# A change to a kernel

A Trainium2 kernel in raw Bass for eight cores. Each change is traced through the code before it is run; then its result is given, and at the end why.

## The inputs

From the reference program:

~~~python
D_MODEL = 1024
BATCH = 4
SEQ = 4096
DEPTH = 1
CHUNK = 64
Q_BLOCK = 128
N_HEADS = 8
HEAD_DIM = 64
V_DIM = 2 * HEAD_DIM
QK_WIDTH = N_HEADS * 2 * HEAD_DIM
ATTN_WIDTH = N_HEADS * V_DIM
CONV_CH = D_MODEL
CONV_WIDTH = 31
D_FF = 4 * D_MODEL
ROPE_THETA = 10000.0
LN_EPS = 1e-5
DEEPNORM_ALPHA = (2.0 * DEPTH) ** 0.25
DEEPNORM_BETA = (8.0 * DEPTH) ** -0.25
SPLIT_SIZES = (QK_WIDTH, QK_WIDTH, ATTN_WIDTH, 2 * CONV_CH, 2 * D_MODEL)
SPLIT_POINTS = tuple(int(v) for v in np.cumsum(SPLIT_SIZES)[:-1])
def setup_inputs(seed: int = 0) -> dict:
    key = jax.random.key(seed)
    ks = jax.random.split(key, 32)
    L, D = DEPTH, D_MODEL
    f32 = jnp.float32
    def nrm(k, shape, scale):
        return jax.random.normal(k, shape, f32) * scale
    x = jax.random.normal(ks[0], (BATCH, SEQ, D), f32)
    offset = jax.random.randint(ks[1], (BATCH, 1), 0, 1024, dtype=jnp.int32)
    positions = (offset + jnp.arange(SEQ, dtype=jnp.int32)[None, :]).astype(jnp.int32)
    s_in = D ** -0.5
    w_q = nrm(ks[2], (L, D, QK_WIDTH), s_in)
    w_k = nrm(ks[3], (L, D, QK_WIDTH), s_in)
    w_v = nrm(ks[4], (L, D, ATTN_WIDTH), s_in * DEEPNORM_BETA)
    w_glu = nrm(ks[5], (L, D, 2 * CONV_CH), s_in)
    w_gate = nrm(ks[6], (L, D, 2 * D), s_in)
    w_in = jnp.concatenate([w_q, w_k, w_v, w_glu, w_gate], axis=-1)
    return {
        "x": x,
        "positions": positions,
        "w_in": w_in,
        "b_glu": nrm(ks[7], (L, 2 * CONV_CH), 0.02),
        "b_gate": nrm(ks[8], (L, 2 * D), 0.02),
        "lambda_q1": nrm(ks[9], (L, HEAD_DIM), 0.1),
        "lambda_k1": nrm(ks[10], (L, HEAD_DIM), 0.1),
        "lambda_q2": nrm(ks[11], (L, HEAD_DIM), 0.1),
        "lambda_k2": nrm(ks[12], (L, HEAD_DIM), 0.1),
        "subln_g": 1.0 + nrm(ks[13], (L, V_DIM), 0.02),
        "dw_kernel": nrm(ks[14], (L, CONV_WIDTH, CONV_CH), CONV_WIDTH ** -0.5),
        "dw_bias": nrm(ks[15], (L, CONV_CH), 0.02),
        "conv_ln_g": 1.0 + nrm(ks[16], (L, CONV_CH), 0.02),
        "conv_ln_b": nrm(ks[17], (L, CONV_CH), 0.02),
        "w_pw2": nrm(ks[18], (L, CONV_CH, D), CONV_CH ** -0.5 * DEEPNORM_BETA),
        "b_pw2": nrm(ks[19], (L, D), 0.02),
        "w_out": nrm(ks[20], (L, D, D), D ** -0.5 * DEEPNORM_BETA),
        "ln1_g": 1.0 + nrm(ks[21], (L, D), 0.02),
        "ln1_b": nrm(ks[22], (L, D), 0.02),
        "w_ff1": nrm(ks[23], (L, D, D_FF), D ** -0.5),
        "w_ff2": nrm(ks[24], (L, D_FF, D), D_FF ** -0.5 * DEEPNORM_BETA),
        "ln2_g": 1.0 + nrm(ks[25], (L, D), 0.02),
        "ln2_b": nrm(ks[26], (L, D), 0.02),
    }
~~~

## The kernel

This version passes the check below. Parts that the changes do not touch are left out, as marked.

~~~python
import math
import numpy as np
from contextlib import ExitStack
import concourse.bass as bass
import concourse.mybir as mybir
from concourse.bass_utils import run_bass_kernel_spmd
F32 = mybir.dt.float32
BF16 = mybir.dt.bfloat16
I32 = mybir.dt.int32
AF = mybir.ActivationFunctionType
ALU = mybir.AluOpType
AX = mybir.AxisListType
D = 1024
KC = 8
SEQ = 4096
NB = 32
NO = 16
H = 8
TOK = 2048
LN_EPS = 1e-5
ALPHA = 2.0 ** 0.25
LAM_INIT = 0.8 - 0.6 * math.exp(0.0)
NPV = 120
NCB = 408
BIG = 2.0 ** 127
NPR = 4480
PI = math.pi
NRB = 4
NA = 4
NT = 3
NG = 4
NP = 5
NW = 5
class Chain:
    def __init__(self, eng, sem):
        self.eng, self.sem, self.n = eng, sem, 0
    def mark(self, ins):
        ins.then_inc(self.sem, 1)
        self.n += 1
    def hold(self):
        self.eng.wait_ge(self.sem, self.n)
class Batch:
    def __init__(self, h, j, slots, first, last, n):
        self.h, self.j, self.slots = h, j, slots
        self.first, self.last = first, last
        self.n = n
        self.buf = n % 2
        self.jj = h * NO + j
def make_batches():
    heads, n = [], 0
    for h in range(H):
        out = []
        for j in range(NO):
            cuts = [list(range(s, min(s + 4, 2 * j + 2))) for s in range(0, 2 * j + 2, 4)]
            for i, slots in enumerate(cuts):
                out.append(Batch(h, j, slots, i == 0, i == len(cuts) - 1, n))
                n += 1
        heads.append(out)
    return heads
class Unit:
    def __init__(self, u, kind, h, i, index):
        self.u, self.kind, self.h, self.i, self.index = u, kind, h, i, index
        self.bank = 6 + u % 2
class Slot:
    def __init__(self, b):
        self.b, self.pieces = b, []
    def done(self, kind):
        return [u for u, half in self.pieces if half and u.kind == kind]
# ... lines 69 to 93 left out
def declare(nc, es):
# ... lines 95 to 117 left out
    k.P8 = es.enter_context(nc.psum_tensor("P8", [128, 8, 512], F32))
    class Region:
        def __init__(self, base):
            self.at = base
        def put(self, name, shape, dtype):
            size = int(np.prod(shape[1:])) * (2 if dtype == BF16 else 4)
            t = nc.alloc_sbuf_tensor_at(name, shape, dtype, offset=self.at)
            self.at += (size + 31) // 32 * 32
            return t
        def several(self, n, name, shape, dtype):
            return [self.put("%s%d" % (name, i), shape, dtype) for i in range(n)]
# ... lines 129 to 217 left out
    r = Region(xn_at)
    k.pr = r.put("pr", [128, 4096], F32)
    k.W = r.several(3, "W", [128, 8, 512], BF16)
    assert r.at <= stage
# ... lines 222 to 225 left out
    r = Region(ra_at)
    k.xo = r.several(2, "xo", [128, D], F32)
    assert r.at <= kq_at
    r = Region(late)
# ... lines 230 to 232 left out
    r = Region(kq_at)
    k.h1 = [r.put("h1_0", [128, 4, D], F32)]
    k.h1b = [r.put("h1b0", [128, D], BF16)]
    assert r.at <= late
    r = Region(pt_end)
    k.h1.append(r.put("h1_1", [128, 4, D], F32))
    k.h1b.append(r.put("h1b1", [128, D], BF16))
    k.h1T = r.put("h1T", [128, KC, 512], BF16)
    k.bst = r.several(2, "bst", [128, 2, 6], F32)
    k.bmv = r.several(2, "bmv", [128, 4], F32)
    k.s = {name: nc.alloc_semaphore(name) for name in (
# ... lines 244 to 251 left out
        "s_gate s_sg s_merge "
        "s_mix s_res1 s_var s_std s_ln1 s_h1b s_ff1 s_relu s_hid s_ff2 s_res2 s_ln2 "
        "s_dve").split()}
    return k
def own_tokens(k, kk, tg):
    return k.xo_bf[:, kk, tg * 512:(tg + 1) * 512]
def phase_tokens(k, kk, hf, t):
    return k.xo_bf[:, kk, hf * 1024:(hf + 1) * 1024].rearrange("p (j q n) -> p q j n", q=8, n=16)[:, 4 * t:4 * t + 4]
def block_tokens(k, kk, tb):
    j = tb // 2
    if tb % 2:
        return k.xo_bf[:, kk, j * 128:(j + 1) * 128]
    return k.xn[j // 4][:, kk, (j % 4) * 128:(j % 4 + 1) * 128]
def step(u):
    return u // 4 % 2, 4 * (u // 8) + u % 4
def group_cut(k, e):
    return k.cq[e // 4 % 2][:, 4 * (e % 4):4 * (e % 4) + 4, :]
def by_block(half, tl):
    return half.rearrange("p (q j n) -> p j q n", q=8, n=16)[:, 4 * tl:4 * tl + 4]
def in_blocks(cols):
    return cols.rearrange("p (j q n) -> p j q n", q=8, n=16)
def raw_cut(k, n):
    tg, c = n // KC, n % KC
    return by_block(k.cm[:, c, tg // 2 * 1024:(tg // 2 + 1) * 1024], tg % 2)
def key_block(sl):
    return 3 * (sl // 2) + 2 * (sl % 2)
def program_sp(k):
# ... lines 279 to 284 left out
    def spread(u):
        hf, c = step(u)
        sp.wait_ge(s["s_us"], u + 1)
        rows = k.ud[hf, c * 128:(c + 1) * 128, :]
        sp.dma_start(out=rows, in_=k.ust[u % 2][:, :, :, :].rearrange("p q j n -> p (q j n)")
                     ).then_inc(s["d_ud%d" % (u % 2)], 16)
        sp.wait_ge(s["d_ud%d" % (u % 2)], 16 * (u // 2 + 1))
        if u >= 3:
            sp.wait_ge(s["s_conv"], 2 * (u - 2))
        sp.dma_start(out=k.U2[u % 3][:, :, :], in_=rows.rearrange("(g c) (q f) -> (c q) g f", c=16, q=8)
                     ).then_inc(s["d_u2%d" % (u % 3)], 16)
    def gather(m):
        hf, c = step(2 * m)
        rows = k.zd[hf, c * 128:(c + 2) * 128, :]
        sp.wait_ge(s["s_y"], 4 * (m + 1))
        sp.dma_start(out=rows.rearrange("(g c) (p f) -> (c p) g f", c=16, p=8), in_=k.cq[m % 2][:, :, :]
                     ).then_inc(s["d_zd"], 16)
        sp.wait_ge(s["d_zd"], 16 * (m + 1))
        if hf:
            sp.wait_ge(s["s_wm"], c + 2)
        sp.dma_start(out=k.cm[:, c:c + 2, hf * 1024:(hf + 1) * 1024],
                     in_=rows.rearrange("(c p) f -> p c f", p=128)).then_inc(s["d_cr"], 16)
# ... lines 307 to 312 left out
    def turn_kq(g):
        h = g // 4
        sp.wait_ge(s["s_qk"], 8 * (g + 1))
        if g == 4:
            sp.wait_ge(s["s_pw2"], 32)
        if h >= 2:
            sp.wait_ge(s["s_score"], k.batches_to[h - 1])
        sp.dma_start_transpose(out=k.KQ[h % 2][:, 12 * (g % 4):12 * (g % 4) + 12, :],
                               in_=k.kq[g % 2][:, :, :].rearrange("p a d -> p (a d)")).then_inc(s["d_kq%d" % (g % 2)], 16)
    def turn_att(h, lo, hi):
        sp.wait_ge(s["s_att16"], NO * h + hi)
        if h:
            sp.wait_ge(s["s_merge"], 4 * h)
        sp.dma_start_transpose(out=k.attT[:, lo * 128:hi * 128].rearrange("p (j t) -> p j t", t=128),
                               in_=k.att16[h % 2][:, lo:hi, :].rearrange("p j d -> p (j d)")
                               ).then_inc(s["d_att" if h < H - 1 else "d_at%d" % (lo // 4)], 16)
    def load_w(q):
        b = q % NW
        if q >= NW:
            tg, r = (q - NW) // 16, (q - NW) % 16
            if r < 8:
                sp.wait_ge(s["s_ff1"], 32 * tg + 4 * (r + 1))
            else:
                sp.wait_ge(s["s_ff2"], 8 * tg + r - 7)
        sp.dma_start(out=k.W[b][:, :, :].rearrange("p a n -> p (a n)"), in_=k.wfb[q % 16]).then_inc(s["d_w%d" % b], 16)
    def turn_h1(tb):
        sp.wait_ge(s["s_h1b"], tb + 1)
        if tb % 4 == 0 and tb:
            sp.wait_ge(s["s_ff1"], 8 * tb)
        sp.dma_start_transpose(out=k.h1T[:, :, (tb % 4) * 128:(tb % 4 + 1) * 128],
                               in_=k.h1b[tb % 2][:, :]).then_inc(s["d_h1T%d" % (tb % 2)], 16)
    for h in range(H):
        if h >= 2:
# ... lines 346 to 349 left out
    sp.wait_ge(s["s_rope"], NB * H)
    sp.dma_start(out=k.pr[:, :], in_=k.prow[0:1, 128:4224].broadcast_to([128, 4096])).then_inc(s["d_pr"], 16)
    sp.wait_ge(s["d_pre"], 256)
    for q in range(3):
        load_w(q)
    for tg in range(4):
# ... lines 356 to 359 left out
    for tb in range(4):
        turn_h1(tb)
    for tg in range(4):
# ... lines 363 to 367 left out
    for tbl in range(4):
        sp.wait_ge(s["d_y%d" % tbl], 64)
def load_wgl(k, u):
    if u >= NG:
        k.nc.gpsimd.wait_ge(k.s["s_glu"], 3 * (u + 1))
    k.nc.gpsimd.dma_start(out=k.wgl[u % NG][:, :, :].rearrange("p k n -> p (k n)"), in_=k.w_glu[u]
                          ).then_inc(k.s["d_wgl%d" % (u % NG)], 16)
def load_xt(k, tg):
    k.nc.gpsimd.dma_start(
        out=k.xo_bf[:, :, tg * 512:(tg + 1) * 512],
        in_=k.xoT[:, tg * 512:(tg + 1) * 512].rearrange("(k p) n -> p k n", p=128),
    ).then_inc(k.s["d_xt%d" % tg], 16)
def load_xh(k, hf):
    k.nc.gpsimd.dma_start(
        out=k.xh_bf[:, :, :], in_=k.xhT[:, hf * 256:(hf + 1) * 256].rearrange("(k p) n -> p k n", p=128),
    ).then_inc(k.s["d_xh"], 16)
def load_wqkv(k, h):
    hb = h % 2
    k.nc.gpsimd.dma_start(out=k.wqkv[hb][:, :, :].rearrange("p k n -> p (k n)"), in_=k.w_qkv[h]).then_inc(k.s["d_wqkv%d" % hb], 16)
def load_wg(k, h):
    k.nc.gpsimd.dma_start(out=k.wg[:, :, :].rearrange("p k n -> p (k n)"), in_=k.w_gate[h]).then_inc(k.s["d_wg"], 16)
def program_pool(k, units, slots):
# ... lines 390 to 407 left out
    def squares(e):
        cut = group_cut(k, e)
        po.wait_ge(s["s_y"], e + 1)
        if e >= 2:
            po.wait_ge(s["s_stat"], e - 1)
        po.tensor_tensor(out=k.ysq[e % 2][:, :, :], in0=cut, in1=cut, op=ALU.mult).then_inc(s["s_ysq"], 1)
    def center(n):
        tg, c = n // KC, n % KC
        po.wait_ge(s["d_cr"], 16 * (8 if tg // 2 else 6))
        po.wait_ge(s["s_bc"], 2 * (tg // 2) + 1)
        if n >= NT:
            po.wait_ge(s["s_z"], n - NT + 1)
        po.tensor_tensor(out=in_blocks(k.t1[n % NT][:, :]), in0=raw_cut(k, n), in1=by_block(k.bmean[:, :], tg % 2),
                         op=ALU.subtract).then_inc(s["s_t0"], 1)
# ... lines 422 to 462 left out
    def rope(u):
        p, tb, g = u.index, u.i, u.index // 8
        cs = slice(0, 4) if tb % 2 else slice(2, 4)
        RA = k.ra[p % NRB][:, :].rearrange("p (c t d) -> p c t d", c=4, t=2)
        RB = k.rb[p % NRB][:, :].rearrange("p (c t d) -> p c t d", c=4, t=2)
        lo = 3 * (tb % 8 // 2) + tb % 2
        hi = lo + 1 + tb % 2
        QK = k.kq[g % 2][:, lo:hi, :].rearrange("p a (c t d) -> p (a c) t d", c=2, t=2)
# ... lines 471 to 473 left out
        po.tensor_tensor(out=QK[:, :, 0, :], in0=RA[:, cs, 0, :], in1=RB[:, cs, 1, :], op=ALU.subtract)
        po.tensor_tensor(out=QK[:, :, 1, :], in0=RB[:, cs, 0, :], in1=RA[:, cs, 1, :], op=ALU.add).then_inc(s["s_qk"], 1)
    def root(b):
        rs = k.rs[b.jj % NA]
        po.wait_ge(s["s_nrm"], b.jj + 1)
        mark(po.tensor_scalar(out=rs[:, 1:2], in0=rs[:, 0:1], scalar1=1.0 / 128.0, scalar2=LN_EPS, op0=ALU.mult, op1=ALU.add))
        po.tensor_tensor(out=rs[:, 2:3], in0=rs[:, 1:2], in1=cst[:, 3:4], op=ALU.pow).then_inc(s["s_rs"], 1)
    own = Chain(po, s["s_pool"])
    def mark(ins):
        own.mark(ins)
        own.hold()
# ... lines 485 to 524 left out
    def load_xo(tb):
        if tb >= 2:
            po.wait_ge(s["s_res1"], 2 * (tb - 1))
        po.dma_start(out=k.xo[tb % 2][:, :], in_=k.xown[tb * 128:(tb + 1) * 128, :]).then_inc(s["d_xo%d" % (tb % 2)], 16)
    def store(tb):
        po.wait_ge(s["s_ln2"], tb + 1)
        po.dma_start(out=k.y[tb * 128:(tb + 1) * 128, :], in_=k.h1[tb // 4 % 2][:, tb % 4, :]).then_inc(s["d_y%d" % (tb % 4)], 16)
    po.wait_ge(s["s_qk"], NB * H)
    for tb in range(6):
        load_xo(tb)
    for tg in range(4):
        for tb in range(4 * tg + 6, min(4 * tg + 10, 16)):
            load_xo(tb)
        for tb in range(4 * tg, 4 * tg + 4):
            store(tb)
def program_pe(k, units, slots):
    pe, s, P8 = k.nc.tensor, k.s, k.P8
    def glu(u):
        hf, c = step(u)
        pe.wait_ge(s["d_wgl%d" % (c % NG)], 16 * (c // NG + 1))
        for t in range(3):
# ... lines 546 to 554 left out
            for part in range(2):
                for kk in range(KC):
                    rhs = k.xh_bf[:, kk, :] if t == 2 else phase_tokens(k, kk, hf, t)
                    bank = P8[:, 2 * part + g % 2, 0:n]
                    if t < 2:
                        bank = bank.rearrange("p (q j n) -> p q j n", q=4, n=16)
                    mm = pe.matmul(bank, k.wgl[c % NG][:, kk, part * 128:(part + 1) * 128], rhs,
                                   start=(kk == 0), stop=(kk == KC - 1))
            mm.then_inc(s["s_glu"], 1)
    def conv(u):
        hf, c = step(u)
        pe.wait_ge(s["s_wm"], c + 1)
        pe.wait_ge(s["d_u2%d" % (u % 3)], 16 * (u // 3 + 1))
        for b in range(2):
            if u >= 1:
                pe.wait_ge(s["s_y"], 2 * u - 1 + b)
            for gi in range(4):
                rows = k.U2[u % 3][:, 4 * b + gi, :].rearrange("p (j n) -> p j n", n=20)
                out = P8[:, 4 + b, gi * 128:(gi + 1) * 128].rearrange("p (j n) -> p j n", n=16)
                for m in range(5):
                    mm = pe.matmul(out, k.Wm[c % 4][:, 4 * b + gi, m, :], rows[:, :, 4 - m:20 - m], start=(m == 0),
                                   stop=(m == 4))
            mm.then_inc(s["s_conv"], 1)
    def stats(u):
        cols = slice(128 * step(u)[0], 128 * step(u)[0] + 128)
        for e in (2 * u, 2 * u + 1):
            cut = group_cut(k, e)
            pe.wait_ge(s["s_y"], e + 1)
            for gi in range(4):
                pe.matmul(P8[:, 6, cols], k.oneb[:, :], cut[:, gi, :], start=(e == 0 and gi == 0), stop=False,
                          skip_group_check=True)
            pe.wait_ge(s["s_ysq"], e + 1)
            for gi in range(4):
                mm = pe.matmul(P8[:, 7, cols], k.oneb[:, :], k.ysq[e % 2][:, gi, :], start=(e == 0 and gi == 0),
                               stop=False, skip_group_check=True)
            mm.then_inc(s["s_stat"], 1)
    def spread(hf):
        if hf == 0:
            pe.wait_ge(s["s_u"], 48)
        for i in range(2):
# ... lines 595 to 597 left out
            for q in range(8):
                for part in range(3):
                    mm = pe.matmul(P8[:, 2 * i + q // 4, q % 4 * 128:q % 4 * 128 + 128],
                                   k.first[:, q:q + 1].to_broadcast([128, 128]), k.parts[i][:, part, :],
                                   start=(q % 4 == 0 and part == 0), stop=False, skip_group_check=True)
            mm.then_inc(s["s_spread"], 1)
    def pw2(o):
        tg, dc = o // KC, o % KC
# ... lines 606 to 612 left out
        for c in range(KC):
            mm = pe.matmul(P8[:, o % 4, :], k.wpw[:, c, dc * 128:(dc + 1) * 128], k.zT[tg % 2][:, c, :],
                           start=(c == 0), stop=(c == KC - 1))
        mm.then_inc(s["s_pw2"], 1)
    for u in range(2 * KC):
        glu(u)
        if u >= 2:
            conv(u - 2)
        if u >= 3:
            stats(u - 3)
    conv(14)
    stats(13)
    conv(15)
    stats(14)
    spread(0)
    stats(15)
    pe.wait_ge(s["s_norm"], 2)
    def unit(u, half):
        if half == 0:
            if u.kind == "proj" and u.i == 0:
                pe.wait_ge(s["d_wqkv%d" % (u.h % 2)], 16 * (u.h // 2 + 1))
            if u.kind == "gate" and u.i == 0:
                pe.wait_ge(s["d_wg"], 16 * (u.h + 1))
            if u.u >= 2:
                before = units[u.u - 2]
                pe.wait_ge(s["s_rope" if before.kind == "proj" else "s_sg"], before.index + 1)
        for kk in range(4 * half, 4 * half + 4):
            if u.kind == "proj":
                c0 = 0 if u.i % 2 else 128
                mm = pe.matmul(P8[:, u.bank, c0:384], block_tokens(k, kk, u.i), k.wqkv[u.h % 2][:, kk, c0:384],
                               start=(kk == 0), stop=(kk == KC - 1))
            else:
                part = u.i % 2
                mm = pe.matmul(P8[:, u.bank, :], k.wg[:, kk, part * 128:(part + 1) * 128], own_tokens(k, kk, u.i // 2),
                               start=(kk == 0), stop=(kk == KC - 1))
        if half:
            mm.then_inc(s["s_proj" if u.kind == "proj" else "s_gate"], 1)
    turned = 0
    def scores(b):
        nonlocal turned
        g = 4 * b.h + (2 * b.j + 1) // 8
        while turned <= g:
            pe.wait_ge(s["d_kq%d" % (turned % 2)], 16 * (turned // 2 + 1))
            turned += 1
        if b.n >= 2:
            pe.wait_ge(s["s_exp"], b.n - 1)
        else:
            pe.wait_ge(s["s_cm2"], 32)
        KQ = k.KQ[b.h % 2]
        for c in range(2):
            for i, sl in enumerate(b.slots):
                mm = pe.matmul(P8[:, 2 * b.buf + c, i * 128:(i + 1) * 128], KQ[64 * c:64 * c + 64, key_block(sl), :],
                               KQ[64 * c:64 * c + 64, 3 * b.j + 1, :], start=True, stop=True)
        mm.then_inc(s["s_score"], 1)
    def values(b):
        pt = k.PT[b.n % NP]
        if b.last:
            pe.wait_ge(s["s_msk"], b.jj + 1)
        else:
            pe.wait_ge(s["s_exp"], b.n + 1)
        if b.first and b.jj >= 2:
            pe.wait_ge(s["s_nrm"], b.jj - 1)
        if b.first and b.j == 0:
            pe.wait_ge(s["s_rope"], NB * (b.h + 1))
            if b.h < 2:
                pe.wait_ge(s["s_ones"], b.h + 1)
        for c in range(2):
            for i, sl in enumerate(b.slots):
                mm = pe.matmul(P8[:, 4 + b.jj % 2, c * 129:(c + 1) * 129], pt[:, c, i * 128:(i + 1) * 128],
                               k.VX[b.h % 2][:, sl, 0:129], start=(b.first and c == 0 and i == 0), stop=False,
                               skip_group_check=True)
        mm.then_inc(s["s_pv"], 1)
    def mix(tg):
        if tg == 0:
            pe.wait_ge(s["d_wout"], 16)
            pe.wait_ge(s["s_merge"], 4 * (H - 1) + 1)
            pe.wait_ge(s["s_sg"], 8 * H)
        else:
            pe.wait_ge(s["s_merge"], 4 * H)
            if tg >= 2:
                pe.wait_ge(s["s_res2"], 8 * (tg - 1))
        for i in range(8):
            tb, hf = 4 * tg + i // 2, i % 2
            if i >= 4:
                pe.wait_ge(s["s_res1"], 8 * tg + i - 3)
            if tg == 0 and i == 2:
                pe.wait_ge(s["s_nrm"], H * NO)
            for c in range(KC):
                mm = pe.matmul(P8[:, 4 + (i + 2) % 4, :], k.cm[:, c, tb * 128:(tb + 1) * 128],
                               k.Wout[:, c, hf * 512:(hf + 1) * 512], start=(c == 0), stop=(c == KC - 1))
            mm.then_inc(s["s_mix"], 1)
    for u in units[:NB]:
        if u.i == 8:
            spread(1)
        if u.i % 8 == 0:
            pe.wait_ge(s["d_xn%d" % (u.i // 8)], 16)
        unit(u, 0)
        unit(u, 1)
    for o in range(32):
        pw2(o)
    scores(slots[0].b)
    scores(slots[1].b)
    for n in range(0, len(slots), 2):
        if n + 2 < len(slots):
            scores(slots[n + 2].b)
            scores(slots[n + 3].b)
        for u, half in slots[n].pieces + slots[n + 1].pieces:
            unit(u, half)
        values(slots[n].b)
        values(slots[n + 1].b)
    mix(0)
    def ff1(tg):
        pe.wait_ge(s["d_h1T0"], 32 * (tg + 1))
        pe.wait_ge(s["d_h1T1"], 32 * (tg + 1))
        if tg == 0:
            pe.wait_ge(s["s_exp"], k.batches_to[H])
        for f in range(32):
            n, q = tg * 32 + f, tg * 16 + f // 4
            if f % 4 == 0:
                pe.wait_ge(s["d_w%d" % (q % NW)], 16 * (q // NW + 1))
            if f >= 4:
                pe.wait_ge(s["s_relu"], n - 3)
            elif f == 0 and tg:
                pe.wait_ge(s["s_res2"], 8 * tg - 4)
            for c in range(KC):
                mm = pe.matmul(P8[:, f % 4, :], k.W[q % NW][:, c, (f % 4) * 128:(f % 4 + 1) * 128], k.h1T[:, c, :],
                               start=(c == 0), stop=(c == KC - 1))
            mm.then_inc(s["s_ff1"], 1)
    def ff2(tg, hf):
        if hf == 0:
            pe.wait_ge(s["s_relu"], 32 * (tg + 1))
        elif tg < 3:
            pe.wait_ge(s["s_res1"], 8 * (tg + 2))
        else:
            pe.wait_ge(s["s_res2"], 8 * tg)
        if tg == 3 and hf == 1:
            for g8 in range(4):
                q = 16 * tg + 12 + g8
                pe.wait_ge(s["d_w%d" % (q % NW)], 16 * (q // NW + 1))
            for tbl in range(4):
                for g8 in range(4):
                    for fl in range(8):
                        mm = pe.matmul(P8[:, 4 * hf + tbl, :], k.hidT[:, 8 * g8 + fl, tbl * 128:(tbl + 1) * 128],
                                       k.W[(16 * tg + 12 + g8) % NW][:, fl, :], start=(g8 == 0 and fl == 0),
                                       stop=(g8 == 3 and fl == 7))
                mm.then_inc(s["s_ff2"], 1)
            return
        for g8 in range(4):
            q = tg * 16 + 8 + hf * 4 + g8
            pe.wait_ge(s["d_w%d" % (q % NW)], 16 * (q // NW + 1))
            pe.wait_ge(s["s_hid"], 32 * tg + 8 * g8 + 8)
            for tbl in range(4):
                for fl in range(8):
                    mm = pe.matmul(P8[:, 4 * hf + tbl, :], k.hidT[:, 8 * g8 + fl, tbl * 128:(tbl + 1) * 128], k.W[q % NW][:, fl, :],
                                   start=(g8 == 0 and fl == 0), stop=(g8 == 3 and fl == 7))
            mm.then_inc(s["s_ff2"], 1)
    for tg in range(4):
        ff1(tg)
        if tg < 3:
            mix(tg + 1)
        ff2(tg, 0)
        ff2(tg, 1)
def program_act(k, units, slots):
    ac, s, P8, cst, pv = k.nc.scalar, k.s, k.P8, k.cst, k.pv
    def gate(u):
        c = step(u)[1]
        for t in range(3):
            g = 3 * u + t
            n = 256 if t == 2 else 512
            ac.wait_ge(s["s_glu"], g + 1)
            if g >= 2:
                ac.wait_ge(s["s_u"], g - 1)
            ac.activation(out=k.sgb[g % 2][:, 0:n], in_=P8[:, 2 + g % 2, 0:n], func=AF.Sigmoid, bias=pv[:, 8 + c:9 + c],
                          scale=1.0).then_inc(s["s_sig"], 1)
    def tables():
        ac.wait_ge(s["s_cst"], 1)
        for i, dst in enumerate((k.sinT, k.cosT)):
            ac.wait_ge(s["s_ang"], i + 1)
            ac.activation(out=dst[:, :, :], in_=k.ang2[:, :, :], func=AF.Sin, bias=cst[:, 0:1],
                          scale=1.0).then_inc(s["s_trig"], 1)
        ac.wait_ge(s["s_lam"], 1)
        ac.activation(out=k.lamc[:, 2:4], in_=k.lamc[:, 0:2], func=AF.Exp, bias=cst[:, 0:1],
                      scale=1.0).then_inc(s["s_lexp"], 1)
    def root(hf):
        ac.wait_ge(s["s_norm"], hf + 1)
        ac.activation(out=k.msq[:, :], in_=k.msq[:, :], func=AF.Sqrt, bias=cst[:, 2:3], scale=1.0).then_inc(s["s_sqrt"], 1)
    def spread(hf):
        for i, dst in enumerate((k.bmean, k.brstd)):
            ac.wait_ge(s["s_spread"], 2 * hf + i + 1)
            if hf:
                ac.wait_ge(s["s_t1" if i else "s_t0"], 16)
            ac.copy(out=dst[:, :].rearrange("p (b n) -> p b n", b=2), in_=P8[:, 2 * i:2 * i + 2, :]).then_inc(s["s_bc"], 1)
    def silu(n):
        tg, c = n // KC, n % KC
        if tg >= 2:
            ac.wait_ge(s["s_pw2"], 8 * (tg - 1))
        ac.wait_ge(s["s_t1"], n + 1)
        ac.activation(out=k.zT[tg % 2][:, c, :], in_=k.t1[n % NT][:, :], func=AF.Silu,
                      bias=pv[:, 112 + c:113 + c], scale=pv[:, 104 + c:105 + c]).then_inc(s["s_z"], 1)
    def pointwise(o):
        tg, dc = o // KC, o % KC
        ac.wait_ge(s["s_pw2"], o + 1)
        ac.activation(out=k.cm[:, dc, tg * 512:(tg + 1) * 512], in_=P8[:, o % 4, :], func=AF.Identity,
                      bias=k.pvh[:, 16 + dc:17 + dc], scale=0.5).then_inc(s["s_cm2"], 1)
    ac.wait_ge(s["d_init"], 80)
    tables()
    for u in range(2 * KC):
        gate(u)
        if u == 14:
            root(0)
    spread(0)
    root(1)
    for n in range(16):
        silu(n)
    spread(1)
    for o in range(8):
        pointwise(o)
    for n in range(16, 32):
        silu(n)
        pointwise(n - 8)
    for o in range(24, 32):
        pointwise(o)
    def exponential(b):
        n = len(b.slots) * 128
        ac.wait_ge(s["s_score"], b.n + 1)
        if b.n >= NP:
            ac.wait_ge(s["s_pv"], b.n - NP + 1)
        ac.activation(out=k.PT[b.n % NP][:, :, 0:n], in_=P8[:, 2 * b.buf:2 * b.buf + 2, 0:n], func=AF.Exp, bias=cst[:, 0:1],
                      scale=0.125).then_inc(s["s_exp"], 1)
    def sigmoid(u):
        part, c = u.i % 2, 8 * (u.i % 2) + u.h
        if u.h < H - 1:
            dst = k.sC if part else k.sA
            if u.index >= 2:
                ac.wait_ge(s["s_merge"], u.index // 2)
        else:
            dst = k.sl[u.i]
            if u.i == 0:
                ac.wait_ge(s["s_proj"], NB * H)
                ac.wait_ge(s["d_kq0"], 16 * 2 * H)
                ac.wait_ge(s["d_kq1"], 16 * 2 * H)
        ac.wait_ge(s["s_gate"], u.index + 1)
        ac.activation(out=dst[:, :], in_=P8[:, u.bank, :], func=AF.Tanh, bias=k.pvh[:, c:c + 1],
                      scale=0.5).then_inc(s["s_sg"], 1)
    for n in range(0, len(slots), 2):
        exponential(slots[n].b)
        exponential(slots[n + 1].b)
        if n >= 2:
            for u in slots[n - 2].done("gate") + slots[n - 1].done("gate"):
                sigmoid(u)
    for u in slots[-2].done("gate") + slots[-1].done("gate"):
        sigmoid(u)
    def std(n):
        ac.wait_ge(s["s_var"], n + 1)
        ac.activation(out=k.bmv[n % 2][:, 2:3], in_=k.bmv[n % 2][:, 1:2], func=AF.Sqrt, bias=cst[:, 2:3],
                      scale=1.0).then_inc(s["s_std"], 1)
    def ln1(tg):
        for r in range(5):
            tb = 4 * tg + r
            if r < 4:
                std(ln_place(1, tb))
            if r >= 1:
                ac.wait_ge(s["s_ln1"], tb)
                if tb - 1 >= 2:
                    ac.wait_ge(s["d_h1T%d" % ((tb - 1) % 2)], 16 * ((tb - 1) // 2))
                ac.copy(out=k.h1b[(tb - 1) % 2][:, :], in_=k.h1[tg % 2][:, r - 1, :]).then_inc(s["s_h1b"], 1)
    def relu(tg, f):
        n = 32 * tg + f
        ac.wait_ge(s["s_ff1"], n + 1)
        if n >= 4:
            ac.wait_ge(s["s_hid"], n - 3)
        ac.activation(out=k.hr[f % 4][:, :], in_=P8[:, f % 4, :], func=AF.Relu, bias=cst[:, 0:1],
                      scale=1.0).then_inc(s["s_relu"], 1)
    ln1(0)
    for tg in range(4):
        for f in range(32):
            relu(tg, f)
            if tg >= 1 and f % 6 == 2 and f // 6 < 4:
                std(ln_place(2, 4 * (tg - 1) + f // 6))
        if tg < 3:
            ln1(tg + 1)
    for r in range(4):
        std(ln_place(2, 12 + r))
def program_dve(k, units, slots):
    ve, s, P8, pv = k.nc.vector, k.s, k.P8, k.pv
    own = Chain(ve, s["s_dve"])
    def tables():
        ve.wait_ge(s["s_cst"], 1)
        own.mark(ve.tensor_copy(out=k.posf[:, :], in_=k.posi[:, :]))
        c1 = 6.28125
        c2 = 2 * PI - c1
        own.hold()
        own.mark(ve.tensor_tensor(out=k.ang[:, :, :], in0=k.posf[:, :].unsqueeze(2).broadcast_to([128, NB, 32]),
                                  in1=k.invf[:, :].unsqueeze(1).to_broadcast([128, NB, 32]), op=ALU.mult))
        for i in range(2):
            if i == 1:
                own.mark(ve.tensor_scalar(out=k.ang[:, :, :], in0=k.ang[:, :, :], scalar1=0.5 * PI, scalar2=None, op0=ALU.add))
            own.hold()
            own.mark(ve.tensor_scalar(out=k.angi[:, :, :], in0=k.ang[:, :, :], scalar1=1.0 / (2 * PI), scalar2=None,
                                      op0=ALU.mult))
            own.hold()
            own.mark(ve.tensor_copy(out=k.angn[:, :, :], in_=k.angi[:, :, :]))
            own.hold()
            if i == 1:
                ve.wait_ge(s["s_trig"], 1)
            own.mark(ve.scalar_tensor_tensor(out=k.ang2[:, :, :], in0=k.angn[:, :, :], scalar=-c1, in1=k.ang[:, :, :],
                                             op0=ALU.mult, op1=ALU.add))
            own.hold()
            own.mark(ve.scalar_tensor_tensor(out=k.ang2[:, :, :], in0=k.angn[:, :, :], scalar=-c2, in1=k.ang2[:, :, :],
                                             op0=ALU.mult, op1=ALU.add))
            own.hold()
            ve.tensor_scalar(out=k.ang2[:, :, :], in0=k.ang2[:, :, :], scalar1=-3.141592, scalar2=3.141592,
                             op0=ALU.max, op1=ALU.min).then_inc(s["s_ang"], 1)
        ve.tensor_tensor(out=k.lq[:, 0:64], in0=k.pr0[:, 128:192], in1=k.pr0[:, 192:256], op=ALU.mult)
        own.mark(ve.tensor_tensor(out=k.lq[:, 64:128], in0=k.pr0[:, 256:320], in1=k.pr0[:, 320:384], op=ALU.mult))
        own.hold()
        ve.reduce_sum(out=k.lamc[:, 0:1], in_=k.lq[:, 0:64], axis=AX.X)
        ve.reduce_sum(out=k.lamc[:, 1:2], in_=k.lq[:, 64:128], axis=AX.X).then_inc(s["s_lam"], 1)
        ve.tensor_scalar(out=k.sg04[:, :], in0=k.pr0[:, 0:128], scalar1=0.5 * (1.0 - LAM_INIT), scalar2=None, op0=ALU.mult)
        ve.tensor_scalar(out=k.pvh[:, :], in0=pv[:, 16:40], scalar1=0.5, scalar2=None, op0=ALU.mult)
        ve.wait_ge(s["s_lexp"], 1)
        own.mark(ve.tensor_tensor(out=k.lamc[:, 4:5], in0=k.lamc[:, 2:3], in1=k.lamc[:, 3:4], op=ALU.subtract))
        own.hold()
        ve.tensor_scalar(out=k.lamc[:, 5:6], in0=k.lamc[:, 4:5], scalar1=-1.0, scalar2=-LAM_INIT, op0=ALU.mult,
                         op1=ALU.add).then_inc(s["s_consts"], 1)
    def taps(c):
        if c >= 4:
            ve.wait_ge(s["s_conv"], 2 * (c + 1))
        for b in range(2):
            mm = ve.tensor_tensor(
                out=k.Wm[c % 4][:, 4 * b:4 * b + 4, :, :].rearrange("p g m (c q) -> p (g m) c q", q=8),
                in0=k.dwl[c][:, b * 160:(b + 1) * 160].rearrange("p (a q) -> p a q", q=8).unsqueeze(2).to_broadcast([128, 20, 16, 8]),
                in1=k.mask16[:, :].unsqueeze(1).unsqueeze(3).to_broadcast([128, 20, 16, 8]), op=ALU.mult)
        mm.then_inc(s["s_wm"], 1)
    def glu(u):
        hf, c = step(u)
        rows = k.ust[u % 2][:, :, :, :].rearrange("p q j n -> p (q j) n")
        if u >= 2:
            ve.wait_ge(s["d_ud%d" % (u % 2)], 16 * (u // 2))
        for t in range(3):
            g = 3 * u + t
            n = 256 if t == 2 else 512
            out = rows[:, :, 0:4] if t == 2 else rows[:, 32 * t:32 * t + 32, 4:20]
            w = 4 if t == 2 else 16
            ve.wait_ge(s["s_sig"], g + 1)
            ve.scalar_tensor_tensor(out=out, in0=P8[:, g % 2, 0:n].rearrange("p (r n) -> p r n", n=w),
                                    scalar=pv[:, c:c + 1],
                                    in1=k.sgb[g % 2][:, 0:n].rearrange("p (r n) -> p r n", n=w),
                                    op0=ALU.add, op1=ALU.mult).then_inc(s["s_u"], 1)
        ve.wait_ge(s["s_u"], 3 * u + 3)
        first = k.ust[u % 2][:, :, 0, 0:4]
        ve.tensor_scalar(out=first, in0=first, scalar1=1.0 if hf else k.hv[:, 0:1], scalar2=None,
                         op0=ALU.mult).then_inc(s["s_us"], 1)
    def bias(e):
        c, b, m = step(e // 2)[1], e % 2, e // 4
        ve.wait_ge(s["s_conv"], e + 1)
        if e % 4 == 0 and m >= 2:
            ve.wait_ge(s["d_zd"], 16 * (m - 1))
            ve.wait_ge(s["s_stat"], 4 * (m - 1))
        ve.tensor_tensor(out=group_cut(k, e), in0=P8[:, 4 + b, :].rearrange("p (g t) -> p g t", t=128),
                         in1=pv[:, 40 + 8 * c + 4 * b:44 + 8 * c + 4 * b].unsqueeze(2).broadcast_to([128, 4, 128]),
                         op=ALU.add).then_inc(s["s_y"], 1)
    def norm(hf):
        cols = slice(128 * hf, 128 * hf + 128)
        ve.wait_ge(s["s_stat"], 32 if hf else 24)
        if hf:
            ve.wait_ge(s["s_spread"], 2)
        own.mark(ve.tensor_copy(out=k.mean[:, :], in_=P8[:, 6, cols]))
        own.hold()
        own.mark(ve.tensor_tensor(out=k.msq[:, :], in0=P8[:, 6, cols], in1=k.mean[:, :], op=ALU.mult))
        own.hold()
        ve.tensor_tensor(out=k.msq[:, :], in0=P8[:, 7, cols], in1=k.msq[:, :], op=ALU.subtract).then_inc(s["s_norm"], 1)
    def split(i, table):
        out = k.parts[i]
        own.mark(ve.tensor_copy(out=out[:, 0, :], in_=table[:, :]))
        for part in range(1, 3):
            own.hold()
            own.mark(ve.tensor_tensor(out=table[:, :], in0=table[:, :], in1=out[:, part - 1, :], op=ALU.subtract))
            own.hold()
            last = ve.tensor_copy(out=out[:, part, :], in_=table[:, :])
            if part == 1:
                own.mark(last)
        last.then_inc(s["s_parts"], 1)
    def deviation(hf):
        ve.wait_ge(s["s_sqrt"], hf + 1)
        own.mark(ve.reciprocal(out=k.rstd[:, :], in_=k.msq[:, :]))
        own.hold()
        split(1, k.rstd)
    def scale(n):
        tg = n // KC
        ve.wait_ge(s["s_t0"], n + 1)
        if n % 16 == 0:
            ve.wait_ge(s["s_bc"], 2 * (tg // 2) + 2)
        t1 = in_blocks(k.t1[n % NT][:, :])
        ve.tensor_tensor(out=t1, in0=t1, in1=by_block(k.brstd[:, :], tg % 2), op=ALU.mult).then_inc(s["s_t1"], 1)
    ve.wait_ge(s["d_init"], 80)
    tables()
# ... lines 1010 to 1035 left out
    def rope(u):
        p, h, tb = u.index, u.h, u.i
        c0 = 0 if tb % 2 else 128
        nco = 4 if tb % 2 else 2
        cs = slice(4 - nco, 4)
        pps = P8[:, u.bank, :]
        T = pps[:, c0:256].rearrange("p (c t d) -> p c t d", c=nco, t=2)
        cosb = k.cosT[:, tb, :].unsqueeze(1).unsqueeze(1).to_broadcast([128, nco, 2, 32])
        sinb = k.sinT[:, tb, :].unsqueeze(1).unsqueeze(1).to_broadcast([128, nco, 2, 32])
        RA = k.ra[p % NRB][:, :].rearrange("p (c t d) -> p c t d", c=4, t=2)
        RB = k.rb[p % NRB][:, :].rearrange("p (c t d) -> p c t d", c=4, t=2)
# ... lines 1047 to 1051 left out
        ve.tensor_copy(out=k.VX[h % 2][:, tb, 0:128], in_=pps[:, 256:384])
        if p >= NRB:
            ve.wait_ge(s["s_qk"], p - NRB + 1)
        ve.tensor_tensor(out=RA[:, cs], in0=T, in1=cosb, op=ALU.mult)
        ve.tensor_tensor(out=RB[:, cs], in0=T, in1=sinb, op=ALU.mult).then_inc(s["s_rope"], 1)
    def mask(b):
        n = len(b.slots) * 128
        pt = k.PT[b.n % NP][:, :, n - 256:n]
        ve.wait_ge(s["s_exp"], b.n + 1)
        ve.tensor_tensor(out=pt, in0=pt, in1=k.cmask[:, :].unsqueeze(1).to_broadcast([128, 2, 256]),
                         op=ALU.min).then_inc(s["s_msk"], 1)
    def difference(b):
        bank, st, d, A, rs = P8[:, 4 + b.jj % 2, :], k.nst[b.jj % 2], k.dd[b.jj % 2], k.Aj[b.jj % NA], k.rs[b.jj % NA]
        ve.wait_ge(s["s_pv"], b.n + 1)
        own.mark(ve.reciprocal(out=st[:, 0:2], in_=bank[:, 0:258].rearrange("p (c v) -> p c v", c=2)[:, :, 128]))
        own.hold()
        own.mark(ve.tensor_tensor(out=st[:, 2:3], in0=st[:, 1:2], in1=k.lamc[:, 5:6], op=ALU.mult))
        own.mark(ve.tensor_scalar(out=d[:, :], in0=bank[:, 0:128], scalar1=st[:, 0:1], scalar2=None, op0=ALU.mult))
        own.hold()
        own.mark(ve.scalar_tensor_tensor(out=A[:, :], in0=bank[:, 129:257], scalar=st[:, 2:3], in1=d[:, :],
                                         op0=ALU.mult, op1=ALU.add))
        own.hold()
        ve.scalar_tensor_tensor(out=k.junk[:, :], in0=A[:, :], scalar=1.0, in1=A[:, :], op0=ALU.mult, op1=ALU.mult,
                                accum_out=rs[:, 0:1]).then_inc(s["s_nrm"], 1)
    def normed(b):
        if b.j == 0 and b.h >= 2:
            ve.wait_ge(s["d_att"], 16 * (b.h - 1))
        ve.wait_ge(s["s_rs"], b.jj + 1)
        ve.scalar_tensor_tensor(out=k.att16[b.h % 2][:, b.j, :], in0=k.Aj[b.jj % NA][:, :], scalar=k.rs[b.jj % NA][:, 2:3],
                                in1=k.sg04[:, :], op0=ALU.mult, op1=ALU.mult).then_inc(s["s_att16"], 1)
    def merge(h, tg):
        sl = slice(tg * 512, (tg + 1) * 512)
        A, C = (k.sA, k.sC) if h < H - 1 else (k.sl[2 * tg], k.sl[2 * tg + 1])
        if h < H - 1:
            ve.wait_ge(s["d_att"], 16 * (h + 1))
        else:
            ve.wait_ge(s["d_at%d" % tg], 16)
        ve.wait_ge(s["s_sg"], 8 * h + 2 * tg + 2)
        ve.scalar_tensor_tensor(out=A[:, :], in0=A[:, :], scalar=1.0, in1=k.attT[:, sl], op0=ALU.add, op1=ALU.mult)
        own.mark(ve.scalar_tensor_tensor(out=C[:, :], in0=C[:, :], scalar=1.0, in1=k.cm[:, h, sl], op0=ALU.add, op1=ALU.mult))
        own.hold()
        ve.tensor_tensor(out=k.cm[:, h, sl], in0=A[:, :], in1=C[:, :], op=ALU.add).then_inc(s["s_merge"], 1)
    for i in range(16):
        scale(i)
        rope(units[2 * i])
        rope(units[2 * i + 1])
    for n in range(16, 32):
        scale(n)
    diff, norm, ready = None, [], []
    for n, slot in enumerate(slots):
        b = slot.b
        if b.last:
            mask(b)
        for u in slot.done("proj"):
            rope(u)
        if diff is not None:
            difference(diff)
            norm.append((n + 2, diff))
        diff = b if b.last else None
        while norm and norm[0][0] <= n:
            normed(norm.pop(0)[1])
        while ready and ready[0][0] <= n:
            merge(*ready.pop(0)[1])
        ready += [(n + 2, (u.h, u.i // 2)) for u in slot.done("gate") if u.i % 2]
    difference(diff)
    for _, b in norm:
        normed(b)
    normed(diff)
    for _, unit in ready:
        merge(*unit)
    ve.wait_ge(s["d_pr"], 16)
    def stats(n, row):
        st, mv = k.bst[n % 2], k.bmv[n % 2]
        ve.bn_stats(out=st[:, 0, :], in_=row[:, 0:512])
        own.mark(ve.bn_stats(out=st[:, 1, :], in_=row[:, 512:1024]))
        own.hold()
        ve.bn_aggr(out=mv[:, 0:2], in_=st[:, :, :].rearrange("p a b -> p (a b)")).then_inc(s["s_var"], 1)
    def normalize(n, row, g, b, done):
        mv = k.bmv[n % 2]
        ve.wait_ge(s["s_std"], n + 1)
        own.mark(ve.reciprocal(out=mv[:, 3:4], in_=mv[:, 2:3]))
        own.mark(ve.scalar_tensor_tensor(out=row, in0=row, scalar=mv[:, 0:1], in1=g, op0=ALU.subtract, op1=ALU.mult))
        own.hold()
        ve.scalar_tensor_tensor(out=row, in0=row, scalar=mv[:, 3:4], in1=b, op0=ALU.mult, op1=ALU.add).then_inc(done, 1)
    def ln1(tg):
        for r in range(5):
            if r < 4:
                tb = 4 * tg + r
                ve.wait_ge(s["d_xo%d" % (tb % 2)], 16 * (tb // 2 + 1))
                if tg >= 2:
                    ve.wait_ge(s["d_y%d" % r], 16 * (tg - 1))
                for hf in range(2):
                    hs = slice(hf * 512, (hf + 1) * 512)
                    ve.wait_ge(s["s_mix"], 2 * tb + hf + 1)
                    mm = ve.scalar_tensor_tensor(out=k.h1[tg % 2][:, r, hs], in0=k.xo[tb % 2][:, hs], scalar=ALPHA,
                                                 in1=P8[:, 4 + (2 * r + hf + 2) % 4, :], op0=ALU.mult, op1=ALU.add)
                    mm.then_inc(s["s_res1"], 1)
                ve.wait_ge(s["s_res1"], 2 * tb + 2)
                stats(ln_place(1, tb), k.h1[tg % 2][:, r, :])
            if r >= 1:
                normalize(ln_place(1, 4 * tg + r - 1), k.h1[tg % 2][:, r - 1, :], k.pr[:, 0:1024], k.pr[:, 1024:2048],
                          s["s_ln1"])
    def res2(tg, hf, r):
        hs = slice(hf * 512, (hf + 1) * 512)
        if tg == 3 and hf == 1:
            ve.wait_ge(s["s_ff2"], 8 * tg + 4 + r + 1)
        elif r == 0:
            ve.wait_ge(s["s_ff2"], 8 * tg + 4 * hf + 4)
        ve.scalar_tensor_tensor(out=k.h1[tg % 2][:, r, hs], in0=k.h1[tg % 2][:, r, hs], scalar=ALPHA, in1=P8[:, 4 * hf + r, :],
                                op0=ALU.mult, op1=ALU.add).then_inc(s["s_res2"], 1)
    def stats2(tg, r):
        ve.wait_ge(s["s_res2"], 8 * tg + 4 + r + 1)
        stats(ln_place(2, 4 * tg + r), k.h1[tg % 2][:, r, :])
    def normalize2(tg, r):
        normalize(ln_place(2, 4 * tg + r), k.h1[tg % 2][:, r, :], k.pr[:, 2048:3072], k.pr[:, 3072:4096], s["s_ln2"])
    def hidden(tg, f):
        hr = k.hr[f % 4][:, :]
        ve.wait_ge(s["s_relu"], tg * 32 + f + 1)
        ve.tensor_tensor(out=k.hidT[:, f, :], in0=hr, in1=hr, op=ALU.mult).then_inc(s["s_hid"], 1)
    ln1(0)
    for tg in range(4):
        for f in range(32):
            hidden(tg, f)
            if tg >= 1 and f % 3 == 2 and f // 3 < 9:
                i = f // 3
                if i % 2 == 0 and i < 8:
                    stats2(tg - 1, i // 2)
                if i % 2 == 1:
                    normalize2(tg - 1, i // 2)
        if tg < 3:
            ln1(tg + 1)
        for r in range(4):
            res2(tg, 0, r)
        if tg < 3:
            for r in range(4):
                res2(tg, 1, r)
    for r in range(4):
        res2(3, 1, r)
        stats2(3, r)
        normalize2(3, r)
def ln_place(which, tb):
    tg, r = tb // 4, tb % 4
    if which == 1:
        return r if tg == 0 else 4 + 8 * (tg - 1) + r
    return 8 + 8 * tg + r if tg < 3 else 28 + r
def build_program():
    nc = bass.Bass("TRN2", target_bir_lowering=False)
    es = ExitStack()
    k = declare(nc, es)
    heads = make_batches()
    units, slots = make_slots(heads)
    k.batches_to = [sum(len(bs) for bs in heads[:h]) for h in range(H + 1)]
    program_sp(k)
    program_pool(k, units, slots)
    program_pe(k, units, slots)
    program_act(k, units, slots)
    program_dve(k, units, slots)
    return nc
def token_order():
    return np.arange(128).reshape(16, 8).T.reshape(-1)
def core_out(out, core):
    b, half = core // 2, core % 2
    idx = np.concatenate([(2 * j + half) * 128 + token_order() for j in range(NO)])
    return out[b][idx]
def make_in_maps(inp):
    x = np.asarray(inp["x"], dtype=np.float32)
    positions = np.asarray(inp["positions"]).astype(np.int32)
    f = lambda k: np.ascontiguousarray(np.asarray(inp[k], dtype=np.float32)[0])
    w_in, w_pw2, w_out = f("w_in"), f("w_pw2"), f("w_out")
    def tiles(*bases):
        parts = [w_in[:, b:b + 1024].reshape(KC, 128, 8, 128) for b in bases]
        return np.ascontiguousarray(np.stack(parts, axis=3).transpose(2, 1, 0, 3, 4).reshape(8, 128, KC * 128 * len(bases)))
    w_qkv, w_glu, w_gate = tiles(0, 1024, 2048), tiles(3072, 4096), tiles(5120, 6144)
    w_ff = np.concatenate([
        f("w_ff1").reshape(8, 128, 8, 512).transpose(2, 1, 0, 3).reshape(8, 128, 4096),
        f("w_ff2").reshape(4, 8, 128, 2, 512).transpose(3, 0, 2, 1, 4).reshape(8, 128, 4096)])
    col = lambda v, n: np.asarray(v, dtype=np.float32).reshape(n, 128).T
    grp = lambda v: np.repeat(np.asarray(v, dtype=np.float32).reshape(64, 16).T, 8, axis=0)
    pvec = np.concatenate([
        col(inp["b_glu"][0], 16), col(inp["b_gate"][0], 16), col(inp["b_pw2"][0], 8),
        grp(inp["dw_bias"][0]), col(inp["conv_ln_g"][0], 8), col(inp["conv_ln_b"][0], 8)], axis=1).astype(np.float32)
    assert pvec.shape == (128, NPV)
    dwk = np.asarray(inp["dw_kernel"], dtype=np.float32)[0]
    dwl = np.zeros((8, 16, 64, 5, 8), dtype=np.float32)
    for q in range(8):
        for m in range(5):
            for p in range(8):
                lag = 8 * m + p - q
                if 0 <= lag < 31:
                    dwl[q, :, :, m, p] = dwk[30 - lag].reshape(64, 16).T
    dwl = np.ascontiguousarray(dwl.transpose(1, 0, 2, 3, 4).reshape(128, 8, 320))
    prow = np.concatenate([
        np.asarray(inp[k], dtype=np.float32).reshape(-1) for k in
        ["subln_g", "ln1_g", "ln1_b", "ln2_g", "ln2_b", "lambda_q1", "lambda_k1", "lambda_q2", "lambda_k2"]
    ]).reshape(1, NPR).astype(np.float32)
    order = token_order()
    late = order >= 64
    maps = []
    for core in range(8):
# ... lines 1251 to 1269 left out
        cblk[:, 16:144] = np.tile(np.eye(8) / 1024.0, (16, 16))
# ... lines 1271 to 1277 left out
def kernel(**inputs):
    maps = make_in_maps(inputs)
    nc = build_program()
    res = run_bass_kernel_spmd(nc, maps, core_ids=list(range(8)))
    out = np.zeros((4, SEQ, D), dtype=np.float32)
    for core in range(8):
        b, half = core // 2, core % 2
        yc = np.asarray(res.results[core]["y"], dtype=np.float32)
        for j in range(NO):
            g = 2 * j + half
            out[b, g * 128 + token_order()] = yc[j * 128:(j + 1) * 128]
    return out
~~~

## The check

Each version is built for the chip and then run in the instruction-level simulator with its race detector on. The run must end, and the outputs must be finite and agree with the reference within bounds. A version can fail by a data race, a semaphore race, a deadlock, NaN or inf, wrong values, a read of memory that it has not written, or a refusal by the build. The simulator fills memory that was never written with NaN and refuses most reads of bytes that still belong to an earlier tile. The race detector takes semaphore waits and drains, with what follows from them, as order. Queue order serves between TensorE's matmuls and transposes, except in the row-tile case below; on another engine it does not order a compute instruction's write after an earlier compute instruction's read, whatever the distance. It also counts as data races, when nothing orders them, two engines on one PSUM bank and 32-partition quadrant, reads included; two matmuls from different row tiles of one tiling mode into one bank and quadrant; and two Pool instructions in which different Q7 cores both read or both write the same 16 partitions, the cores being counted from each operand's start partition. A wait on an engine's compute instruction covers its earlier compute instructions. Most reads of SBUF or PSUM bytes last written under another tensor's name are refused, padding included.

## Change 1, to the kernel above

~~~diff
--- before.py
+++ after.py
@@ -693,7 +693,7 @@
                 pe.wait_ge(s["s_res2"], 8 * (tg - 1))
         for i in range(8):
             tb, hf = 4 * tg + i // 2, i % 2
-            if i >= 4:
+            if tg or i >= 4:
                 pe.wait_ge(s["s_res1"], 8 * tg + i - 3)
             if tg == 0 and i == 2:
                 pe.wait_ge(s["s_nrm"], H * NO)
@@ -766,9 +766,10 @@
                     mm = pe.matmul(P8[:, 4 * hf + tbl, :], k.hidT[:, 8 * g8 + fl, tbl * 128:(tbl + 1) * 128], k.W[q % NW][:, fl, :],
                                    start=(g8 == 0 and fl == 0), stop=(g8 == 3 and fl == 7))
             mm.then_inc(s["s_ff2"], 1)
+    mix(1)
     for tg in range(4):
         ff1(tg)
-        if tg < 3:
+        if 0 < tg < 3:
             mix(tg + 1)
         ff2(tg, 0)
         ff2(tg, 1)
@@ -866,16 +867,18 @@
         ac.wait_ge(s["s_var"], n + 1)
         ac.activation(out=k.bmv[n % 2][:, 2:3], in_=k.bmv[n % 2][:, 1:2], func=AF.Sqrt, bias=cst[:, 2:3],
                       scale=1.0).then_inc(s["s_std"], 1)
+    def cast(tb):
+        ac.wait_ge(s["s_ln1"], tb + 1)
+        if tb >= 2:
+            ac.wait_ge(s["d_h1T%d" % (tb % 2)], 16 * (tb // 2))
+        ac.copy(out=k.h1b[tb % 2][:, :], in_=k.h1[tb // 4 % 2][:, tb % 4, :]).then_inc(s["s_h1b"], 1)
     def ln1(tg):
         for r in range(5):
             tb = 4 * tg + r
             if r < 4:
                 std(ln_place(1, tb))
             if r >= 1:
-                ac.wait_ge(s["s_ln1"], tb)
-                if tb - 1 >= 2:
-                    ac.wait_ge(s["d_h1T%d" % ((tb - 1) % 2)], 16 * ((tb - 1) // 2))
-                ac.copy(out=k.h1b[(tb - 1) % 2][:, :], in_=k.h1[tg % 2][:, r - 1, :]).then_inc(s["s_h1b"], 1)
+                cast(tb - 1)
     def relu(tg, f):
         n = 32 * tg + f
         ac.wait_ge(s["s_ff1"], n + 1)
@@ -887,9 +890,12 @@
     for tg in range(4):
         for f in range(32):
             relu(tg, f)
-            if tg >= 1 and f % 6 == 2 and f // 6 < 4:
-                std(ln_place(2, 4 * (tg - 1) + f // 6))
-        if tg < 3:
+            if f % 6 == 2 and f // 6 < 4:
+                std(ln_place(2, 4 * (tg - 1) + f // 6) if tg else ln_place(1, 4 + f // 6))
+        if tg == 0:
+            for tb in range(4, 8):
+                cast(tb)
+        elif tg < 3:
             ln1(tg + 1)
     for r in range(4):
         std(ln_place(2, 12 + r))
@@ -1133,24 +1139,29 @@
         own.mark(ve.scalar_tensor_tensor(out=row, in0=row, scalar=mv[:, 0:1], in1=g, op0=ALU.subtract, op1=ALU.mult))
         own.hold()
         ve.scalar_tensor_tensor(out=row, in0=row, scalar=mv[:, 3:4], in1=b, op0=ALU.mult, op1=ALU.add).then_inc(done, 1)
+    def res1(tb):
+        tg, r = tb // 4, tb % 4
+        ve.wait_ge(s["d_xo%d" % (tb % 2)], 16 * (tb // 2 + 1))
+        if tg >= 2:
+            ve.wait_ge(s["d_y%d" % r], 16 * (tg - 1))
+        for hf in range(2):
+            hs = slice(hf * 512, (hf + 1) * 512)
+            ve.wait_ge(s["s_mix"], 2 * tb + hf + 1)
+            mm = ve.scalar_tensor_tensor(out=k.h1[tg % 2][:, r, hs], in0=k.xo[tb % 2][:, hs], scalar=ALPHA,
+                                         in1=P8[:, 4 + (2 * r + hf + 2) % 4, :], op0=ALU.mult, op1=ALU.add)
+            mm.then_inc(s["s_res1"], 1)
+    def stats1(tb):
+        ve.wait_ge(s["s_res1"], 2 * tb + 2)
+        stats(ln_place(1, tb), k.h1[tb // 4 % 2][:, tb % 4, :])
+    def normalize1(tb):
+        normalize(ln_place(1, tb), k.h1[tb // 4 % 2][:, tb % 4, :], k.pr[:, 0:1024], k.pr[:, 1024:2048], s["s_ln1"])
     def ln1(tg):
         for r in range(5):
             if r < 4:
-                tb = 4 * tg + r
-                ve.wait_ge(s["d_xo%d" % (tb % 2)], 16 * (tb // 2 + 1))
-                if tg >= 2:
-                    ve.wait_ge(s["d_y%d" % r], 16 * (tg - 1))
-                for hf in range(2):
-                    hs = slice(hf * 512, (hf + 1) * 512)
-                    ve.wait_ge(s["s_mix"], 2 * tb + hf + 1)
-                    mm = ve.scalar_tensor_tensor(out=k.h1[tg % 2][:, r, hs], in0=k.xo[tb % 2][:, hs], scalar=ALPHA,
-                                                 in1=P8[:, 4 + (2 * r + hf + 2) % 4, :], op0=ALU.mult, op1=ALU.add)
-                    mm.then_inc(s["s_res1"], 1)
-                ve.wait_ge(s["s_res1"], 2 * tb + 2)
-                stats(ln_place(1, tb), k.h1[tg % 2][:, r, :])
+                res1(4 * tg + r)
+                stats1(4 * tg + r)
             if r >= 1:
-                normalize(ln_place(1, 4 * tg + r - 1), k.h1[tg % 2][:, r - 1, :], k.pr[:, 0:1024], k.pr[:, 1024:2048],
-                          s["s_ln1"])
+                normalize1(4 * tg + r - 1)
     def res2(tg, hf, r):
         hs = slice(hf * 512, (hf + 1) * 512)
         if tg == 3 and hf == 1:
@@ -1169,16 +1180,23 @@
         ve.wait_ge(s["s_relu"], tg * 32 + f + 1)
         ve.tensor_tensor(out=k.hidT[:, f, :], in0=hr, in1=hr, op=ALU.mult).then_inc(s["s_hid"], 1)
     ln1(0)
+    for tb in range(4, 8):
+        res1(tb)
     for tg in range(4):
         for f in range(32):
             hidden(tg, f)
-            if tg >= 1 and f % 3 == 2 and f // 3 < 9:
+            if f % 3 == 2 and f // 3 < 8:
                 i = f // 3
-                if i % 2 == 0 and i < 8:
-                    stats2(tg - 1, i // 2)
-                if i % 2 == 1:
+                if i % 2 == 0:
+                    if tg:
+                        stats2(tg - 1, i // 2)
+                    else:
+                        stats1(4 + i // 2)
+                elif tg:
                     normalize2(tg - 1, i // 2)
-        if tg < 3:
+                else:
+                    normalize1(4 + i // 2)
+        if 0 < tg < 3:
             ln1(tg + 1)
         for r in range(4):
             res2(tg, 0, r)
~~~

### Trace

1. Hunks in order.
- PE `mix`: the `s_res1` wait now also covers i < 4 when tg > 0; banks 4 to 7.
- PE main: `mix(1)` moves before `ff1(0)`; the loop keeps mix(2) and mix(3).
- ACT: `cast(tb)` is factored out; it touches `s_ln1`, `d_h1T*`, `h1b`, `h1`, `s_h1b`.
- ACT main: at tg 0 the `std` calls for tb 4 to 7 sit in the relu loop at f = 2, 8, 14, 20, and the casts follow the loop.
- DVE: `res1`, `stats1`, `normalize1` are factored out of `ln1`.
- DVE main: res1(4..7) run right after `ln1(0)`; their stats and normalisation go into the tg 0 hidden loop; `f // 3 < 9` becomes `< 8`.

2. Do the PSUM banks of mix(1) close? The bank is `4 + (i + 2) % 4`, so i = 0..7 gives 6,7,4,5,6,7,4,5. mix(0) i = 4..7 left 6,7,4,5, and their readers are res1 numbers 5 to 8. mix(1) waits `8 * tg + i - 3`: i=0 waits 5, i=3 waits 8, i=4 waits 9, i=7 waits 12. Number 9 is res1(4) hf 0, reading bank 4+(0+0+2)%4 = 6, which is mix(1) i=0. Each wait names exactly the previous reader of its bank. Without the new condition i=0..3 would have been open; `if tg or i >= 4` closes them.

3. Can PE and DVE block each other here? mix(1) i=4 needs s_res1 9. DVE reaches res1(4) after `ln1(0)`, whose mix(0) counts 1..8 come earlier on PE. Inside, normalize of tb 3 needs s_std 4. ACT's order is std 0, std 1, cast 0, std 2, cast 1, std 3, cast 2, cast 3. std(3) precedes cast(2), and cast(1) needs only s_ln1 2. So DVE proceeds with no dependence on ff1. res1(4) then waits s_mix 9, the end of mix(1) i=0, which needed s_res1 5. The chain alternates forward to s_mix 16 and s_res1 16.

4. Does `xo` arrive? res1(4) waits d_xo0 at 48: loads 0, 2, 4. Pool's load 4 waits s_res1 6 and load 5 waits 8, both from ln1(0). Load 6 waits 10 (res1(4) done), load 7 waits 12, load 8 waits 14, load 9 waits 16. None needs a store; stores 0 to 3 come after them on Pool. One load per xo semaphore is in flight after the previous count was waited on, so partial increments cannot meet an earlier wait. The Trainium skill's DMA page says only the full 16 means landed, and every wait here is a multiple of 16.

5. Are the bytes of `h1[1]` free when res1(4) writes them, now before ff1(0)? It lies at pt_end; the older occupants' declarations are partly left out, as are parts of program_sp. The order is visible: res1(4) waits s_mix 9, and PE passed `s_merge` 4*H before that matmul. The last merge covers DVE's earlier work, the last gates and the att transposes; PE's completed matmul covers its reads of scores, PT and weights. For tg = 1 there is no earlier store of h1[1] to await. `hr`, `hidT`, W and pr already coexist with h1[1] while tg 1 runs. Thus the earlier write lands after the attention users.

6. Does mix(1) read finished cm? Its columns are 512..1023, written by merges with tg=1; `s_merge` 32 covers all heads. `d_wout` was awaited in mix(0). Order is complete.

7. The hidden loop at tg 0. f=2: ACT does relu(2), then std(ln_place(1,4)) with n = 4+0+0 = 4, waiting s_var 5. DVE does hidden(2), which needs relu(2), then stats1(4), whose s_res1 10 is already counted. f=5: hidden(5), then normalize1(4) waits s_std 5, issued by ACT after relu(2). f=8, 14, 20 give n = 5, 6, 7; f=11, 17, 23 normalise tb 5, 6, 7. i runs 0..7, and the last, i=7, is f=23. The former bound 9 added only i=8, which did nothing for even i ≥ 8, so tg ≥ 1 loses no work. relu(8) waits s_hid 5, available before DVE's stop at f=5 for std 5. No circle forms.

8. Statistics buffers. n order is 0..3, 4..7, then LN2 of tg 0 at 8..11, then 12..15, the same on ACT and DVE. stats n=4 overwrites bst[0] and bmv[0], last used by n=2. `normalize` of n=2 waited s_std 3 (covering bn_aggr 2 and ACT's read), and its `own.hold()` covers its read of mv column 0. Column 3 is rewritten only after s_std 5, which follows aggr 4 and therefore the older final read. n=5 repeats this against n=3, normalised in ln1(0). ACT's write of column 2 for n=4 waits s_var 5, covering the old reciprocal. Reads of rows by LN1's bn_stats wait s_res1. These hazards are all covered by waits, not queue position.

9. Casts. cast(4) waits s_ln1 5 and d_h1T0 32 (tb 0 and 2); cast(5) d_h1T1 32; cast(6) d_h1T0 48, from turn_h1(4). That turn waits s_h1b 5 and s_ff1 32; ff1(0) finishes on its own, since relu ran all 32. These are the conditions the removed block carried (`(tb - 1) // 2` with tb-1 as the block). The exact SP interleaving with load_w is left out; no trigger it waits on in the printed helpers comes later than its consumer.

10. After the loop. DVE goes to res2(0,0,r), waiting s_ff2 4; banks 0..3. It overwrites h1[0], whose cast reads preceded the transposes that ff1(0) awaited. ff2(0,1) uses banks 4..7 and waits s_res1 16, met by res1(7). ff1(1) awaits s_res2 4 and d_h1T 64. mix(2) waits s_res2 8 for the same banks, and its added waits for i=0..3 are s_res1 13..16, already reached. res1(6..7) may overlap ff1(0), but banks 4..7 against 0..3 do not meet.

11. Operands are unchanged instructions, only moved; `res1`, `stats1`, `cast` are defined before use, and no allocation grows. The builder's limits gain nothing new.

12. Weighing: no fault followed from any step. The riskiest access is mix(1)'s early write into banks 6, 7, 4, 5 while DVE still reads mix(0), closed by `if tg or i >= 4`; next is the early write of h1[1], closed by `s_merge` at 4*H ahead of s_mix 9. The remaining doubt is in the omitted SP lines and region layout. The forecast is that the version passes.

Verdict before the run: it passes the check (chance of passing: 90 in 100).

### Result

The version passed the check. It also gave the right result on a Trainium2 chip.

## Why change 1 passed

A near version failed with a data race:

~~~text
PsumBankConflict: PSUM bank conflict (core 0): DVE READ(P8) and the earlier PE WRITE(P8) both use PSUM bank 6, partitions 0-31, and nothing orders them: the earlier instruction is PE instruction #13352 and engine DVE is only synchronized with PE instructions through #13320.
Prior Instruction I-17547 :  PE Matmult out=[dt.float32@P8_set+3072:[[4096, 128], [1, 512]]] in=[dt.bfloat16@Wout_153_set+7168:[[8192, 128], [1, 512]], dt.bfloat16@cm_43_set+14848:[[16384, 128], [1, 128]]] start_tensor_calc=False stop_tensor_calc=True tile_size=(128, 128) tile_position=(0, 0)  update:S[s_mix]++1
[cut]
~~~

From that version to this one:

~~~diff
--- before.py
+++ after.py
@@ -694,5 +694,5 @@
         for i in range(8):
             tb, hf = 4 * tg + i // 2, i % 2
-            if i >= 4:
+            if tg or i >= 4:
                 pe.wait_ge(s["s_res1"], 8 * tg + i - 3)
             if tg == 0 and i == 2:
~~~

The weakest place is the hoisted `mix(1)`. It now directly follows `mix(0)` on PE, and its i = 0 to 3 overwrite banks 6, 7, 4, 5 that `mix(0)` i = 4 to 7 filled. In the earlier kernel `ff1(0)` stood between: its `d_h1T0` and `d_h1T1` waits depend on the casts, hence on `ln1(0)` and all eight tg 0 `res1` reads.

Now `if tg or i >= 4:` supplies that order. i = 0 to 3 wait for `s_res1` 5 to 8, the reads of exactly those banks; i = 4 to 7 wait for 9 to 12.

The near version has only `if i >= 4:`. Its message gives a PE write at P8 offset 3072, which is 6 × 512, bank 6, with cm offset 14848 = 7 × 2048 + 512 and Wout offset 7168 = 7 × 1024. That is the c = 7 matmul of tb 4, hf 0: `mix(1)` i = 0. DVE is synchronized through #13320, 32 instructions earlier, likely `mix(0)` i = 4's last matmul; the reader is then likely `res1(2)` hf 0.

The deciding rule, in the check and the Trainium skill's PSUM page: two engines may not touch one bank and quadrant unordered.

The trace in hindsight. Step 2 decided it: it matched each `mix(1)` bank to its previous reader and named the fault the missing condition would leave, which the near version's run shows. Step 5 rested partly on left-out region declarations and step 9 on left-out SP ordering. The pass settles, for the simulator, that the early `h1[1]` write and the transposes' order hold; the chip run shows a right result once, not the absence of every race.

To carry over. When a matmul block is hoisted past a stage whose waits indirectly protected its PSUM banks, list each bank's last reader and check that a direct wait now covers it, from the first iteration on.
